# A change to a kernel

A Trainium2 kernel in Tile for eight cores. Each change is traced through the code before it is run; then its result is given, and at the end why.

## The inputs

From the reference program:

~~~python
D_MODEL = 2048
BATCH = 1
SEQ = 512
DEPTH = 1
CHUNK = 64
Q_BLOCK = 128
HEAD_DIM = 64
N_HEADS_DIFF = D_MODEL // (4 * HEAD_DIM)
N_HEADS_SB = D_MODEL // (4 * HEAD_DIM)
N_HEADS_CH = D_MODEL // (4 * HEAD_DIM)
DIFF_WIDTH = N_HEADS_DIFF * 2 * HEAD_DIM
SB_WIDTH = N_HEADS_SB * HEAD_DIM
CH_WIDTH = N_HEADS_CH * HEAD_DIM
MIX_WIDTH = DIFF_WIDTH + SB_WIDTH + CH_WIDTH
QKV_WIDTH = 3 * MIX_WIDTH
LEFT_CHUNKS = 8
BAND = (LEFT_CHUNKS + 1) * CHUNK
MAX_REL = 128
N_REL = (CHUNK - 1) + MAX_REL + 1
D_FF = 5632
CONV_WIDTH = 3
NORM_EPS = 1e-6
SUBLN_EPS = 1e-5
kernel_name = 'hybrid_chunk_causal_diff_sb_band_encoder'
_drawn_inputs = setup_float32
def setup_float32(seed: int = 0) -> dict:
    key = jax.random.key(0)
    ks = jax.random.split(key, 20)
    def nrm(k, shape, scale):
        return jax.random.normal(k, shape, jnp.float32) * scale
    def gain(k, shape):
        return 1.0 + nrm(k, shape, 0.05)
    return {
        'x': nrm(ks[0], (BATCH, SEQ, D_MODEL), 1.0),
        'attn_norm': gain(ks[1], (DEPTH, D_MODEL)),
        'w_qkv': nrm(ks[2], (DEPTH, D_MODEL, QKV_WIDTH), D_MODEL ** -0.5),
        'lambda_q1': nrm(ks[3], (DEPTH, HEAD_DIM), 0.1),
        'lambda_k1': nrm(ks[4], (DEPTH, HEAD_DIM), 0.1),
        'lambda_q2': nrm(ks[5], (DEPTH, HEAD_DIM), 0.1),
        'lambda_k2': nrm(ks[6], (DEPTH, HEAD_DIM), 0.1),
        'diff_subln': gain(ks[7], (DEPTH, 2 * HEAD_DIM)),
        'sb_norm': gain(ks[8], (DEPTH, N_HEADS_SB, HEAD_DIM)),
        'rel_bias': nrm(ks[9], (DEPTH, N_HEADS_CH, N_REL), 0.2),
        'ch_norm': gain(ks[10], (DEPTH, N_HEADS_CH, HEAD_DIM)),
        'w_o': nrm(ks[11], (DEPTH, MIX_WIDTH, D_MODEL), MIX_WIDTH ** -0.5),
        'ffn_norm': gain(ks[12], (DEPTH, D_MODEL)),
        'w_gate': nrm(ks[13], (DEPTH, D_MODEL, D_FF), D_MODEL ** -0.5),
        'w_up': nrm(ks[14], (DEPTH, D_MODEL, D_FF), D_MODEL ** -0.5),
        'conv_w': nrm(ks[15], (DEPTH, CONV_WIDTH, D_FF), CONV_WIDTH ** -0.5),
        'conv_b': nrm(ks[16], (DEPTH, D_FF), 0.02),
        'w_down': nrm(ks[17], (DEPTH, D_FF, D_MODEL), D_FF ** -0.5),
        'final_norm': gain(ks[18], (D_MODEL,)),
    }
def setup_float32(seed=0):
    import zlib
    import numpy as np
    out = dict(_drawn_inputs(seed))
    spreads = {}
    factors = {'lambda_q1': 4.379,
     'lambda_k1': 3.175,
     'lambda_q2': 64.0,
     'sb_norm': 2.939,
     'ch_norm': 2.73,
     'conv_b': 6.856,
     'diff_subln': 4.242,
     'ffn_norm': 3.115}
    for name, (base, spread) in spreads.items():
        noise = np.random.default_rng([zlib.crc32(name.encode()), seed]).standard_normal(out[name].shape)
        drawn = base * np.exp(spread * noise) if base else spread * noise
        out[name] = jnp.asarray(drawn.astype(out[name].dtype))
    for name, factor in factors.items():
        out[name] = (out[name] * factor).astype(out[name].dtype)
    return out
def setup_inputs():
    return {k: jnp.asarray(v).astype(jnp.bfloat16) for k, v in setup_float32(0).items()}
~~~

## The kernel

This version passes the check below. Parts that the changes do not touch are left out, as marked.

~~~python
import numpy as np
import concourse.bass as bass
from concourse import mybir
BF = mybir.dt.bfloat16
F32 = mybir.dt.float32
ACT = mybir.ActivationFunctionType
ALU = mybir.AluOpType
AX = mybir.AxisListType
GROUPS = [list(range(8))]
CORES = ("core_a", "core_b", "hbm")
NEG = -30000.0
def input_shard_spec():
    return {
        "w_o": (None, None, CORES),
        "w_gate": (None, None, CORES),
        "w_up": (None, None, CORES),
        "w_down": (None, None, CORES),
        "conv_w": (None, None, CORES),
        "conv_b": (None, CORES),
        "sb_norm": (None, CORES, None),
        "ch_norm": (None, CORES, None),
        "rel_bias": (None, CORES, None),
# ... lines 23 to 25 left out
def _alibi_table():
    p = np.arange(128)[:, None]
    j = np.arange(512)[None, :]
    dist = np.abs(p - j + 384).astype(np.float32)
    tab = np.stack([-(2.0 ** (-(h + 1))) * dist for h in range(8)]).astype(np.float32)
    mask = (j - 384) // 64 > p // 64
    tab = np.where(mask[None], np.float32(NEG), tab)
    return tab.reshape(8 * 128, 512)
class Timeline:
    def __init__(self):
        self.busy = []
# ... lines 37 to 47 left out
def interleave(chains, banks, start, hop=0.2):
    now, free, events = start, banks, {}
    engines = {e: Timeline() for e in "VAP"}
    live = [[g, start, next(g)] for g in chains]
    while live:
        moved = True
        while moved:
            moved = False
            for c in list(live):
                while c[2] is not None and c[2][0] != "burst":
                    kind, arg = c[2][0], c[2][1]
                    if kind == "wait":
                        if arg not in events:
                            break
                        c[1] = max(c[1], events[arg])
                    elif kind == "take":
                        spare = c[2][3] if len(c[2]) > 2 and c[2][2] not in events else 0
                        if free < arg + spare or c[1] > now:
                            break
                        free -= arg
                        c[1] = now
                    elif kind == "give":
                        free += arg
                    elif kind == "set":
                        events[arg] = c[1] + (c[2][2] if len(c[2]) > 2 else 0.0)
                    elif kind == "at":
                        c[1] = max(c[1], arg)
                    elif kind == "ops":
                        last = None
                        for e, d in arg:
                            c[1] = engines[e].reserve(c[1] + (hop if e != last else 0.0), d)
                            last = e
                        c[1] += hop
                    c[2] = next(c[0], None)
                    moved = True
                if c[2] is None:
                    live.remove(c)
        if not live:
            break
        ready = [c for c in live if c[2][0] == "burst"]
        c = next((c for c in ready if c[1] <= now), None)
        if c is None:
            later = [c[1] for c in live if c[2][0] == "burst" or c[2][0] == "take" and c[1] > now]
            assert later, [c[2] for c in live]
            now = min(later)
            continue
        now = max(now, c[1]) + c[2][1]
        c[1] = now
        c[2] = next(c[0], None)
        if c[2] is None:
            live.remove(c)
def kernel(tc, ins, outs):
    nc = tc.nc
    PE, DVE, SC, PL, SP = nc.tensor, nc.vector, nc.scalar, nc.gpsimd, nc.sync
    out = outs[0][0]
    x = ins["x"][0]
    alibi_dram = nc.inline_tensor(_alibi_table(), name="alibi_table")
    relrow_dram = nc.dram_tensor("relrow_scratch", [1, 640], BF)
    SC.preload_act_table_set("natural_log_exp_and_others")
    P = tc.sbuf_pool(name="persist", bufs=1)
    pp = P.__enter__()
    psA_cm = tc.psum_pool(name="ps", bufs=1)
    ps = psA_cm.__enter__()
    def bank(shape, dt=F32, name="pb"):
        return ps.tile(shape, dt, tag="bank", bufs=8, name=name)
    wo = pp.tile([128, 16, 256], BF, name="wo")
    wgu = pp.tile([128, 16, 1408], BF, name="wgu")
    wd = pp.tile([128, 8, 5, 256], BF, name="wd")
    wd6 = pp.tile([128, 4, 256], BF, name="wd6")
    ygd = [pp.tile([128, 8, 256], BF, name=f"ygd{h}") for h in range(2)]
    ygs = [pp.tile([128, 8, 256], BF, name=f"ygs{h}") for h in range(2)]
    xg = [[pp.tile([128, 8, 256 + 4 * m], BF, name=f"xg{h}_{m}") for m in range(2)] for h in range(2)]
    x1T = pp.tile([128, 2, 512], BF, name="x1T")
    xsend = [[pp.tile([128, 256 + 4 * m], BF, name=f"xsend{h}_{m}") for m in range(2)] for h in range(2)]
    ph1_cm = tc.sbuf_pool(name="ph1", bufs=1)
    p1 = ph1_cm.__enter__()
    w1 = p1.tile([128, 16, 2, 3, 64], BF, name="w1")
    w2 = p1.tile([128, 16, 3, 128], BF, name="w2")
    wd_flat = wd[:].rearrange("p r t d -> p (r t d)")
    x0 = p1.tile([128, 2, 2048], BF, name="x0")
    xs = [x0[:], wd_flat[:, 0:4096].rearrange("p (b d) -> p b d", b=2)]
    hT = [p1.tile([128, 16, 256], BF, name=f"hT{h}") for h in range(2)]
    xcol = p1.tile([128, 4, 256], BF, name="xcol")
    ones_f = pp.tile([128, 128], F32, name="ones_f")
    DVE.memset(ones_f[:], 1.0)
    ones_b = pp.tile([128, 128], BF, name="ones_b")
    DVE.memset(ones_b[:], 1.0)
    ident = pp.tile([128, 128], BF, name="ident")
    PL.affine_select(out=ident[:], in_=ones_f[:], pattern=[[-1, 128]], compare_op=ALU.is_equal, fill=0.0, base=0, channel_multiplier=1)
    anti = pp.tile([128, 128], BF, name="anti")
    PL.affine_select(out=anti[:], in_=ones_f[:], pattern=[[1, 128]], compare_op=ALU.is_equal, fill=0.0, base=-127, channel_multiplier=1)
    anti96 = pp.tile([96, 96], BF, name="anti96")
    PL.affine_select(out=anti96[:], in_=ones_f[0:96, 0:96], pattern=[[1, 96]], compare_op=ALU.is_equal, fill=0.0, base=-95, channel_multiplier=1)
    nones = pp.tile([128, 128], BF, name="nones")
    DVE.memset(nones[:], -1.0)
    negU = pp.tile([128, 128], BF, name="negU")
    PL.affine_select(out=negU[:], in_=nones[:], pattern=[[-1, 128]], compare_op=ALU.is_ge, fill=0.0, base=0, channel_multiplier=1)
    ones_d = pp.tile([128, 128], BF, name="ones_d")
    DVE.memset(ones_d[:], 1.0 / 128)
    ones_s = pp.tile([128, 128], BF, name="ones_s")
    DVE.memset(ones_s[:], 0.0)
    DVE.memset(ones_s[0:64, 0:64], 1.0 / 64)
    DVE.memset(ones_s[64:128, 64:128], 1.0 / 64)
    onec = pp.tile([128, 1], BF, name="onec")
    DVE.memset(onec[:], 1.0)
    nhalf = pp.tile([128, 2], F32, name="nhalf")
    DVE.memset(nhalf[:], -0.5)
    eps6 = pp.tile([128, 1], F32, name="eps6")
    DVE.memset(eps6[:], 1e-6)
    eps5 = pp.tile([128, 1], F32, name="eps5")
    DVE.memset(eps5[:], 1e-5)
    relrow = pp.tile([1, 640], BF, name="relrow")
    DVE.memset(relrow[:], 1.0)
    def load_x(h, c, n=512):
        SP.dma_start(
            out=xs[h][:, :, c * n:(c + 1) * n],
            in_=x[h * 256:(h + 1) * 256, c * n:(c + 1) * n].rearrange("(b p) d -> p b d", p=128),
        )
    wq = ins["w_qkv"][0]
    wq1 = wq[:, 3072:6144].rearrange("(k p) (s c) -> p k s c", p=128, c=512)
    wq2 = wq[:, 0:3072].rearrange("(k p) (s c) -> p k s c", p=128, c=1024)
    def load_w1(c):
        for k in range(4 * c, 4 * c + 4):
            SP.dma_start(out=w1[:, k].rearrange("p t s c -> p (t s) c"), in_=wq1[:, k, :, bass.ds(pid * 64, 64)])
    def load_w2(c):
        for k in range(4 * c, 4 * c + 4):
            SP.dma_start(out=w2[:, k], in_=wq2[:, k, :, bass.ds(pid * 128, 128)])
    lamv = pp.tile([128, 4, 64], BF, name="lamv")
    alibi = pp.tile([128, 512], BF, name="alibi")
    prow = pp.tile([6, 128], BF, name="prow")
    DVE.memset(prow[:], 0.0)
    prow2 = pp.tile([24, 128], BF, name="prow2")
    DVE.memset(prow2[:], 0.0)
    gfin = pp.tile([128, 256], BF, name="gfin")
    grow = pp.tile([16, 128], BF, name="grow")
    relb = pp.tile([2, 96], BF, name="relb")
    load_x(0, 0, 256)
    load_x(0, 1, 256)
    for c in range(1, 4):
        load_x(0, c)
    SC.dma_start(out=grow[:], in_=ins["attn_norm"][0].rearrange("(k p) -> k p", p=128))
    SC.dma_start(out=relb[:], in_=ins["rel_bias"][0, 0].rearrange("(a p) -> a p", p=96))
    load_x(1, 0)
    pid = SP.partition_id()
    for c in range(4):
        load_w1(c)
    load_x(1, 1)
    for c in range(4):
# ... lines 196 to 198 left out
    gcol_f = pp.tile([128, 16], F32, name="gcol_f")
    def gains():
        gcol_p = bank([128, 16], BF, name="gcol_p")
        PE.transpose(gcol_p[:], grow[:], ident[0:16, 0:16])
        DVE.tensor_copy(gcol_f[:], gcol_p[:])
    def cw(j, t, m):
        c = 6 + 5 * j + t if t < 5 else 26 + j
        return prm[0:m, c:c + 1]
    prm = pp.tile([128, 32], F32, name="prm")
    neglam = pp.tile([128, 1], F32, name="neglam")
    gy_f = pp.tile([128, 2], F32, name="gy_f")
    gffn_f = prm[:, 4:6]
    def lambda_column(after):
        lam2 = pp.tile([128, 2, 64], F32, name="lam2")
        d = DVE.tensor_tensor(lam2[:], lamv[:, 0:4:2, :], lamv[:, 1:4:2, :], ALU.mult)
        tc.add_manual_dep(d.ins, after.ins.name, mybir.DependencyInfo(mybir.DependencyClass.Sync, mybir.DependencyReason.DATA), reason="order")
        lams = pp.tile([128, 2], F32, name="lams")
        DVE.tensor_reduce(lams[:], lam2[:], AX.X, ALU.add)
        lame = pp.tile([128, 2], F32, name="lame")
        SC.activation(lame[:], lams[:], ACT.Exp)
        DVE.tensor_tensor(neglam[:], lame[:, 1:2], lame[:, 0:1], ALU.subtract)
        DVE.tensor_scalar(neglam[:], neglam[:], -0.2, None, ALU.add)
    def load_parameters():
        SC.dma_start(out=prow[2:3, :], in_=ins["diff_subln"][0:1, :])
        SC.dma_start(out=prow[3:4, 0:64], in_=ins["sb_norm"][0, 0:1, :])
        SC.dma_start(out=prow[3:4, 64:128], in_=ins["ch_norm"][0, 0:1, :])
        SC.dma_start(out=prow[4:6, :], in_=ins["ffn_norm"][0].rearrange("(a p) -> a p", p=128))
        for i, n in enumerate(("lambda_q1", "lambda_k1", "lambda_q2", "lambda_k2")):
            PL.dma_start(out=lamv[:, i, :], in_=ins[n][0:1, :].broadcast_to([128, 64]))
    def load_conv():
        for j in range(4):
            cv = ins["conv_w"][0, j, :] if j < 3 else ins["conv_b"][0, :]
            SP.dma_start(out=prow2[5 * j:5 * j + 5, :], in_=cv[0:640].rearrange("(t p) -> t p", p=128))
        SP.dma_start(out=prow2[20:23, 0:64], in_=ins["conv_w"][0, :, 640:704])
        SP.dma_start(out=prow2[23:24, 0:64], in_=ins["conv_b"][0:1, 640:704])
        SP.dma_start(out=gfin[:], in_=ins["final_norm"].rearrange("(o d) -> o d", o=1).broadcast_to([128, 256]))
    def parameters():
        prm_p = bank([128, 8], BF, name="prm_p")
        PE.transpose(prm_p[:, 0:6], prow[:], ident[0:6, 0:6])
        DVE.tensor_copy(prm[:, 0:6], prm_p[:, 0:6])
        DVE.tensor_scalar(gy_f[:, 0:1], prm[:, 2:3], 0.8, None, ALU.mult)
        DVE.tensor_copy(gy_f[:, 1:2], prm[:, 3:4])
    def conv_parameters():
        cv_p = bank([128, 24], BF, name="cv_p")
        PE.transpose(cv_p[:], prow2[:], ident[0:24, 0:24])
        DVE.tensor_copy(prm[:, 6:30], cv_p[:])
    qbc = p1.tile([128, 2, 512], BF, name="qbc")
    qa = p1.tile([128, 2, 512], BF, name="qa")
    for q in (qbc, qa):
        DVE.memset(q[64:128, 0, :], 0.0)
        DVE.memset(q[0:64, 1, :], 0.0)
    kbc = p1.tile([128, 512], BF, name="kbc")
    ka = p1.tile([128, 512], BF, name="ka")
    vbc = p1.tile([128, 4, 2, 64], BF, name="vbc")
    va = p1.tile([128, 4, 128], BF, name="va")
    rb2 = [pp.tile([128, 256], F32, name=f"rb{h}") for h in range(2)]
    rst = [p1.tile([128, 2], F32, name=f"rst{h}") for h in range(2)]
    def broadcast_rows(pool, r, dst):
        rh = pool.tile([128, 2], BF, name="rh", tag="rh", bufs=2)
        DVE.tensor_copy(rh[:], r[:])
        parts = pool.tile([128, 2, 2], F32, name="rpt", tag="rpt", bufs=2)
        DVE.tensor_copy(parts[:, 0, :], rh[:])
        DVE.tensor_tensor(parts[:, 1, :], r[:], rh[:], ALU.subtract)
        dg = pool.tile([128, 2, 2, 128], BF, name="dgr", tag="dgr", bufs=1)
        for l in range(2):
            for b in range(2):
                DVE.tensor_scalar(dg[:, l, b, :], ident[:], parts[:, l, b:b + 1], None, ALU.mult)
        def finish():
            rp = bank([128, 256], name="rp")
            for l in range(2):
                PE.matmul(rp[:], ones_b[:], dg[:, l].rearrange("p b c -> p (b c)"), start=l == 0, stop=l == 1)
            DVE.tensor_copy(dst[:], rp[:])
        return finish
    ssq = [p1.tile([128, 2, 4], F32, name=f"ssq{h}") for h in range(2)]
    def square_x(h, cs, c):
        for b in range(2):
            SC.activation(wd_flat[:, 4096:4096 + 2048][:, cs], xs[h][:, b, cs], ACT.Square, accum_out=ssq[h][:, b, c:c + 1])
    def rms_x(h, n):
        lg = p1.tile([128, 2], F32, name=f"lg{h}")
        if n > 1:
            DVE.tensor_reduce(lg[:], ssq[h][:, :, 0:n], AX.X, ALU.add)
            src = lg
        else:
            src = ssq[h][:, :, 0]
        SC.activation(lg[:], src if n == 1 else lg[:], ACT.Ln, scale=1.0 / 2048, bias=eps6[:])
        SC.activation(rst[h][:], lg[:], ACT.Exp, scale=-0.5)
    def transpose_chunk(h, c):
        tp = bank([128, 4, 256], BF, name="tp")
        for j in range(4):
            for b in range(2):
                PE.transpose(tp[:, j, b * 128:(b + 1) * 128], xs[h][:, b, (4 * c + j) * 128:(4 * c + j + 1) * 128], ident[:])
        return tp
    def evac_chunk(h, c, tp):
        if (h, c) in ((0, 1), (1, 2)):
            for j in range(4):
                SC.activation(hT[h][:, 4 * c + j, :], tp[:, j, :], ACT.Copy, scale=gcol_f[:, 4 * c + j:4 * c + j + 1])
        else:
            DVE.tensor_tensor(hT[h][:, 4 * c:4 * c + 4, :], tp[:], gcol_f[:, 4 * c:4 * c + 4].unsqueeze(2).broadcast_to([128, 4, 256]), ALU.mult)
    def qk_steps(h, g, ks, qk):
        for k in ks:
            if g == 1:
                lq, lk = (w1[:, k, t, 0:2].rearrange("p s c -> p (s c)") for t in range(2))
            else:
                lq, lk = w2[:, k, 0, :], w2[:, k, 1, :]
            st, sp = k == 0, k == 15
            PE.matmul(qk[:, 0, :], lq, hT[h][:, k, :], start=st, stop=sp, skip_group_check=True)
            last = PE.matmul(qk[:, 1, :], lk, hT[h][:, k, :], start=False, stop=sp, skip_group_check=True)
        return last
    def v_steps(h, g, ks, vv):
        for k in ks:
            rv = w1[:, k, :, 2, :] if g == 1 else w2[:, k, 2, :]
            for b in range(2):
                PE.matmul(vv[:, 2 * h + b, :], hT[h][:, k, b * 128:(b + 1) * 128], rv, start=k == 0 and b == 0 and h == 0, stop=k == 15, skip_group_check=True)
# ... lines 312 to 329 left out
    def qkv_tiles():
        return bank([128, 2, 256], name="qk")
    def v_tile():
        return bank([128, 4, 128], name="vv")
    def band_table():
        relc = pp.tile([96, 2], BF, name="relc")
        relc_p = bank([96, 2], BF, name="relc_p")
        PE.transpose(relc_p[:], relb[:], ident[0:2, 0:2])
        DVE.tensor_copy(relc[:], relc_p[:])
        return lambda: band_finish(relc)
    def band_finish(relc):
# ... lines 341 to 346 left out
        PL.dma_start(out=relrow_dram[:, :], in_=relrow[:])
        band = pp.tile([128, 512], BF, name="band")
        src = relrow_dram[0:1, 0:512]
        PL.dma_start(out=band[:], in_=bass.AP(src.tensor, src.offset, [[1, 128], [1, 512]]))
        PL.memset(band[64:128, 448:512], NEG)
        return band
    def pv(oT, rows, cols, lhs, rhs, first):
        PE.matmul(oT[rows, 0, cols], lhs, rhs, start=first, stop=True, skip_group_check=True)
    def stick_breaking(h, oT):
        blocks = [(0, 256), (1, 128)] if h == 0 else [(0, 256), (1, 256), (2, 256), (3, 128)]
        tiles = [blocks[i:i + 2] for i in range(0, len(blocks), 2)]
        where = {}
        zs, sps, aas = [], [], []
        def diag_off(kb):
            return where[kb][1] + (128 if kb == 2 * h + 1 and where[kb][2] == 256 else 0)
        def mask(t, kb):
            d = t[:, diag_off(kb):diag_off(kb) + 128]
            PL.affine_select(out=d, in_=d, pattern=[[1, 128]], compare_op=ALU.is_gt, fill=0.0, base=0, channel_multiplier=-1)
        def scores():
            for ti, bl in enumerate(tiles):
                W = sum(w for _, w in bl)
# ... lines 368 to 374 left out
            for ti, bl in enumerate(tiles):
                W = sum(w for _, w in bl)
                e = p1.tile([128, 512], F32, name="sbe", tag="sbe", bufs=3)
# ... lines 378 to 385 left out
        def suffix():
# ... lines 387 to 392 left out
            for ti, bl in enumerate(tiles):
                W = sum(w for _, w in bl)
# ... lines 395 to 399 left out
        def values():
            for n, (kb, w) in enumerate(blocks):
                ti, off, _ = where[kb]
                pv(oT, slice(0, 64), slice(256 - w, 256), vbc[:, kb, 0, :], aas[ti][:, off:off + w], n == 0)
        return scores, suffix, values
    def softmax_block(i, maps, table, flipm, kk, name):
        W = (i + 1) * 128
        nm = len(maps)
        negm = p1.tile([128, 2], F32, name=name + "m", tag=name + "m", bufs=2)
        ls = p1.tile([128, 2], F32, name=name + "l", tag=name + "l", bufs=2)
        e = p1.tile([128, nm, 512], BF, name=name + "e", tag=name + "e", bufs=2)
# ... lines 411 to 417 left out
        dg = p1.tile([128, 2, 128], BF, name=name + "d", tag=name + "d", bufs=2)
        pts = p1.tile([128, 512], BF, name=name + "p", tag=name + "p", bufs=2)
        def scores():
# ... lines 421 to 426 left out
            if joint:
                DVE.tensor_reduce(negm[:, 0:nm], tiles[0][0][:], AX.X, ALU.max, negate=True)
            for m in range(nm):
                s, j = tiles[m]
                SC.activation(e[:, m, :W], s[:, j, :], ACT.Exp, bias=negm[:, m:m + 1], accum_out=ls[:, m:m + 1])
            rl = p1.tile([128, 2], F32, name=name + "r", tag=name + "r", bufs=2)
            DVE.reciprocal(rl[:, 0:nm], ls[:, 0:nm])
            if nm == 2:
                DVE.tensor_tensor(rl[:, 1:2], rl[:, 1:2], neglam[:], ALU.mult)
            for m in range(nm):
                DVE.tensor_scalar(dg[:, m, :], ident[:], rl[:, m:m + 1], None, ALU.mult)
        def normalise():
            first = True
            for kb in range(i + 1):
                for m in range(nm):
                    PE.matmul(pt[:, kb * 128:(kb + 1) * 128], e[:, m, kb * 128:(kb + 1) * 128], dg[:, m, :], start=first, stop=True, skip_group_check=True)
                    first = False
            if nm == 2:
                DVE.tensor_copy(pts[:, :W], pt)
            else:
                SC.activation(pts[:, :W], pt, ACT.Copy)
        return scores, normalise, pts
    def attention_block(i, oT, started, diff):
        if diff:
# ... lines 451 to 453 left out
        def values():
            cols = slice((i % 2) * 128, (i % 2) * 128 + 128)
            for kb in range(i + 1):
                w = pts[:, kb * 128:(kb + 1) * 128]
                if diff:
                    pv(oT, slice(0, 128), cols, va[:, kb, :], w, not started)
                else:
                    pv(oT, slice(64, 128), cols, vbc[:, kb, 1, :], w, not started)
                started.append(1)
        return scores, normalise, values
    def head_norm(oT, ones, eps, g, ysend):
        sq = p1.tile([128, 256], BF, name="sq", tag="sq", bufs=2)
        SC.activation(sq[:], oT[:, 0, :], ACT.Square)
        def finish():
            ss = oT[:, 1, :]
            PE.matmul(ss, ones[:], sq[:], start=False, stop=True, skip_group_check=True)
            r = p1.tile([128, 256], F32, name="rr", tag="rr", bufs=1)
            SC.activation(r[:], ss, ACT.Ln, bias=eps[:])
            SC.activation(r[:], r[:], ACT.Exp, scale=-0.5)
            DVE.scalar_tensor_tensor(ysend[:], oT[:, 0, :], g, r[:], ALU.mult, ALU.mult)
        return finish
    korder = list(range(0, 16, 2)) + list(range(1, 16, 2))
    vshared = {}
    def ffn_steps(h, t, gu, ns):
        first = None
        for n in ns:
            k = korder[n]
            xk = xg[h][k % 2][:, k // 2, 0:256]
            if t < 5:
                for i in range(2):
                    d = PE.matmul(gu[:, i, :], wgu[:, k, i * 768 + t * 128:i * 768 + (t + 1) * 128], xk, start=n == 0 and i == 0, stop=n == 15, skip_group_check=True)
            else:
                d = PE.matmul(gu[:, 0, :], wgu[:, k, 640:768], xk, start=n == 0, stop=n == 15)
            first = first or d
        return first
    def ffn_matmul(h, t):
        gu = bank([128, 2, 256], name="gu")
        first = ffn_steps(h, t, gu, range(16))
        tc.add_manual_dep(first.ins, vshared["last"].ins.name, mybir.DependencyInfo(mybir.DependencyClass.NoSync, mybir.DependencyReason.DATA), reason="order")
        return gu
    def rms_x1(h, pool):
        st = pool.tile([128, 2], F32, name="st", tag="st", bufs=2)
        DVE.tensor_reduce(st[:], xg[h][1][:, :, 256:260].rearrange("p r (l b) -> p b r l", b=2), AX.XY, ALU.add)
        DVE.tensor_scalar(st[:], st[:], 1.0 / 2048, 1e-6, ALU.mult, ALU.add)
        PL.tensor_tensor(st[:], st[:], nhalf[:], ALU.pow)
        return broadcast_rows(pool, st, rb2[h])
    ys_d = [p1.tile([128, 256], BF, name=f"ysd{h}") for h in range(2)]
    ys_s = [p1.tile([128, 256], BF, name=f"yss{h}") for h in range(2)]
    with tc.collective(replica_groups=GROUPS, shared_outs=[t[:] for t in ygd + ygs + xg[0] + xg[1]], sems=8) as cc:
        def send(dst, src, sem):
            inc = cc.remote_dma_broadcast_einops(dst[:], src[:], remote_sem=sem, repeat="R p f -> S p R f")
            cc.wait_inc(sem, inc, acquire=[dst[:]])
        class OutProj:
            def __init__(self, h):
                self.h = h
                self.sq = p1.tile([128, 2, 256], BF, name="sqx", tag="sqx", bufs=1)
                self.xo = [bank([128, 2, 256], name="xo") for _ in range(2)]
            def residual(self, m):
                for b in range(2):
                    PE.matmul(self.xo[m][:, 0, b * 128:(b + 1) * 128], xcol[:, 2 * self.h + b, m * 128:(m + 1) * 128], ident[:], start=b == 0, stop=False, skip_group_check=True)
            def heads(self, m, diff, rs):
                src, base = (ygd, 0) if diff else (ygs, 8)
                for r in rs:
                    PE.matmul(self.xo[m][:, 0, :], wo[:, base + r, m * 128:(m + 1) * 128], src[self.h][:, r, :], start=False, stop=diff and r == 7, skip_group_check=True)
            def done(self, m):
                h, xo = self.h, self.xo[m][:, 0, :]
                DVE.tensor_scalar(xsend[h][m][:, 0:256], xo, gffn_f[:, m:m + 1], None, ALU.mult)
                if m == 0:
                    send(xg[h][0], xsend[h][0], cc.sems[4 + 2 * h])
                SC.activation(self.sq[:, m, :], xo, ACT.Square)
                SC.activation(x1T[:, m, h * 256:h * 256 + 256], xo, ACT.Copy)
            def sumsq(self):
                h = self.h
                s1 = self.xo[0][:, 1, 0:2]
                for m in range(2):
                    for b in range(2):
                        self.last = PE.matmul(s1[:, b:b + 1], self.sq[:, m, b * 128:(b + 1) * 128], onec[:], start=False, stop=m == 1, skip_group_check=True)
                DVE.tensor_copy(xsend[h][1][:, 256:258], s1)
                DVE.tensor_tensor(xsend[h][1][:, 258:260], s1, xsend[h][1][:, 256:258], ALU.subtract)
                send(xg[h][1], xsend[h][1], cc.sems[5 + 2 * h])
        qk1, qk3, vv1 = qkv_tiles(), qkv_tiles(), v_tile()
        with tc.manual_schedule(engines={mybir.EngineType.PE, mybir.EngineType.DVE, mybir.EngineType.Activation, mybir.EngineType.Pool}):
            def qkv1(h, c):
                ks = range(4 * c, 4 * c + 4)
                qk_steps(h, 1, ks, (qk1, qk3)[h])
                v_steps(h, 1, ks, vv1)
# ... lines 540 to 553 left out
            load_parameters()
            pid_g = PL.partition_id()
            PL.dma_start(out=alibi[:], in_=alibi_dram[bass.ds(pid_g * 128, 128), :])
            qkv1(0, 0)
            evac_chunk(1, 0, tp)
# ... lines 559 to 566 left out
        def pace(d, n=5):
            if len(paced) >= n:
                tc.add_manual_dep(d.ins, paced[-n].ins.name, mybir.DependencyInfo(mybir.DependencyClass.Sync, mybir.DependencyReason.DATA), reason="pace")
            paced.append(d)
        SP.dma_start(out=xcol[:], in_=x[:, bass.ds(pid * 256, 256)].rearrange("(b p) d -> p b d", p=128))
        wo_d = ins["w_o"][0]
        SP.dma_start(out=wo[:, 0:8, :], in_=wo_d[0:1024, :].rearrange("(r p) d -> p r d", p=128))
        SP.dma_start(out=wo[0:64, 8:16, :], in_=wo_d[1024:1536, :].rearrange("(r p) d -> p r d", p=64))
        SP.dma_start(out=wo[64:128, 8:16, :], in_=wo_d[1536:2048, :].rearrange("(r p) d -> p r d", p=64))
        load_conv()
        for lo, hi in ((0, 384), (384, 704)):
            for c in range(8):
                rows, ks = slice(c * 256, (c + 1) * 256), slice(2 * c, 2 * c + 2)
                for name, off, e in (("w_gate", 0, hi), ("w_up", 768, min(hi, 640))):
                    pace(SP.dma_start(out=wgu[:, ks, off + lo:off + e], in_=ins[name][0, rows, lo:e].rearrange("(k p) f -> p k f", p=128)))
                if lo:
                    pace(SP.dma_start(out=wgu[:, ks, 704:768], in_=ins["w_up"][0, rows, 640:704].rearrange("(k p) f -> p k f", p=128)))
        oTs, oTd, gus = {}, {}, {}
        starts = {("s", 0): [], ("s", 1): [], ("d", 0): [], ("d", 1): []}
        def sb_chain(h):
            nz = h + 1
            yield "wait", f"q{h}"
            if h:
                yield "wait", "sb0"
            yield "take", nz + 1, "oTd0", 2 * h
            oTs[h] = bank([128, 2, 256], name="oTs")
            scores, suffix, values = stick_breaking(h, oTs[h])
            yield "set", f"oTs{h}"
            yield "burst", 0.2 * nz
            scores()
            for d in (0.0, 0.12)[:nz][::-1]:
                yield "ops", [("V", 0.47 + d), ("A", 0.82 + 2 * d), ("V", 0.47 + d)]
            yield "ops", [("P", 0.5)]
            yield "burst", 0.4 * nz
            suffix()
            yield "ops", [("A", 0.4 * nz), ("P", 0.5)]
            yield "burst", 0.3 * nz
            values()
            yield "give", nz
            yield "set", f"sb{h}"
        def softmax_chain(i, diff):
            h = i // 2
            nb = 2 if diff and i >= 2 else 1
            yield "wait", f"qa{h}" if diff else f"oTs{h}"
            if not diff and i >= 2:
                yield "wait", f"c{i - 2}"
            if diff and i % 2:
                yield "wait", f"oTd{h}"
            yield "take", nb + (diff and i % 2 == 0), "oTd0", 0 if h == 0 else 2
            if diff and i % 2 == 0:
                oTd[h] = bank([128, 2, 256], name="oTd")
                yield "set", f"oTd{h}"
            oT = oTd[h] if diff else oTs[h]
            scores, normalise, values = attention_block(i, oT, starts["d" if diff else "s", h], diff)
            yield "burst", (0.14 * (i + 1)) * (1 + diff)
            scores()
            red, ex = 0.07 + 0.13 * (i + 1), 0.23 + 0.105 * (i + 1)
            if diff:
                yield "ops", [("V", 2 * red), ("A", 2 * ex), ("V", 0.5)]
            else:
                yield "ops", [("V", red), ("A", ex), ("V", 0.25)]
            yield "burst", 0.066 * (i + 1) * (1 + diff)
            normalise()
            yield "ops", [("V" if diff else "A", red)]
            yield "burst", 0.066 * (i + 1)
            values()
            yield "give", nb
            yield "set", f"{'d' if diff else 'c'}{i}"
        def norm_chain(h, diff):
            for e in (["prm", f"d{2 * h}", f"d{2 * h + 1}"] if diff else ["prm", f"sb{h}", f"c{2 * h}", f"c{2 * h + 1}"]):
                yield "wait", e
            if diff:
                f = head_norm(oTd[h], ones_d, eps5, gy_f[:, 0:1], ys_d[h])
            else:
                f = head_norm(oTs[h], ones_s, eps6, gy_f[:, 1:2], ys_s[h])
            yield "ops", [("A", 0.26)]
            yield "burst", 0.14
            f()
            yield "ops", [("A", 0.7), ("V", 0.4)]
            if diff:
                send(ygd[h], ys_d[h], cc.sems[2 * h + 1])
            else:
                send(ygs[h], ys_s[h], cc.sems[2 * h])
            yield "set", f"yg{'d' if diff else 's'}{h}", 3.4
            yield "give", 1
        def qkv_chain(h):
            if h == 0:
                vshared[0] = v_tile()
            else:
                yield "wait", "qkv0"
                yield "take", 1
            qk, vv = qkv_tiles(), vshared[0]
            for k in range(16):
                yield "at", 17.0 + 0.65 * k
                yield "burst", 0.4
                d = qk_steps(h, 2, [k], qk)
                if h == 0 and k == 8:
                    lambda_column(d)
                v_steps(h, 2, [k], vv)
            qkv_evac(h, 2, qk, vv)
            yield "set", f"qkv{h}"
            yield "ops", [("A", 0.5), ("V", 1.1)]
            yield "set", f"qa{h}"
            yield "give", 1 + h
        def out_chain(h):
            if h:
                yield "wait", "x1T0"
            yield "wait", f"ygs{h}"
            yield "take", 2
            o = OutProj(h)
            for m in range(2):
                yield "burst", 0.14
                o.residual(m)
                for j in range(2):
                    yield "burst", 0.53
                    o.heads(m, False, range(4 * j, 4 * j + 4))
            yield "wait", f"ygd{h}"
            for m in range(2):
                for j in range(2):
                    yield "burst", 0.53
                    o.heads(m, True, range(4 * j, 4 * j + 4))
                o.done(m)
                if m == 0:
                    yield "set", f"x{h}_0", 4.0
            yield "set", f"x1T{h}"
            yield "ops", [("A", 0.52)]
            yield "burst", 0.06
            o.sumsq()
            vshared["last"] = o.last
            yield "ops", [("V", 0.6)]
            yield "set", f"x{h}_1", 3.4
            yield "give", 2
        def ffn_chain(t):
            yield "wait", "x0_0"
            yield "take", 1
            yield "at", 46.0 if t < 3 else 57.0
            gus[t] = bank([128, 2, 256], name="gu")
            for n in range(16):
                if n == 8:
                    yield "wait", "x0_1"
                yield "burst", 0.27
                ffn_steps(0, t, gus[t], [n])
        def rms_chain():
            yield "wait", "x0_1"
            yield "take", 2
            f = rms_x1(0, p1)
# ... lines 713 to 718 left out
        def first_chain():
            arrive = (0.0, 17.3, 27.5, 28.3)
            for c in range(4):
                if c:
                    yield "at", arrive[c]
                    yield "take", 1
                    yield "burst", 0.95
                    evac_chunk(1, c, transpose_chunk(1, c))
                    yield "ops", [("A", 1.44)] if c == 2 else [("V", 1.14)]
                    yield "give", 1
                    for k in range(4 * c, 4 * c + 4):
                        yield "burst", 0.4
                        qk_steps(1, 1, [k], qk3)
                        v_steps(1, 1, [k], vv1)
                        if k % 4 == 1:
                            yield "ops", [("A", 1.22)]
                            square_x(1, slice(c * 512, (c + 1) * 512), c)
                            if c == 3:
                                rms_x(1, 4)
                                rows = broadcast_rows(p1, rst[1], rb2[1])
            yield "ops", [("V", 0.6)]
            yield "take", 1
            yield "burst", 0.27
            rows()
            yield "give", 1
            qkv_evac(1, 1, qk3, vv1)
            yield "ops", [("V", 1.8)]
            yield "set", "q1"
            yield "give", 2
        def start_chain():
            yield "ops", [("V", 1.0)]
            yield "set", "q0"
            yield "at", 20.0
            yield "take", 1
            yield "burst", 0.13
            parameters()
            yield "ops", [("V", 0.3)]
            yield "give", 1
            yield "set", "prm"
        chains = [rms_chain(), norm_chain(0, False), norm_chain(0, True),
                  sb_chain(0), softmax_chain(0, False), softmax_chain(1, False),
                  softmax_chain(0, True), softmax_chain(1, True),
                  start_chain(), qkv_chain(0),
                  norm_chain(1, False), norm_chain(1, True), sb_chain(1), softmax_chain(2, False), softmax_chain(3, False),
                  first_chain(), out_chain(0), softmax_chain(2, True), softmax_chain(3, True), qkv_chain(1),
                  out_chain(1), ffn_chain(0), ffn_chain(1), ffn_chain(2), ffn_chain(3)]
        with tc.manual_schedule(engines={mybir.EngineType.PE, mybir.EngineType.Activation}):
            interleave(chains, 4, 17.0)
        wdd = ins["w_down"][0].rearrange("(r f) d -> r f d", r=8)
        for r in range(8):
            pace(SP.dma_start(out=wd[:, r], in_=wdd[r, 0:640, :].rearrange("(t p) d -> p t d", p=128)), 2)
        for o in range(2):
            pace(SP.dma_start(out=wd6[o * 64:o * 64 + 64], in_=wdd[o:8:2, 640:704, :].rearrange("r p d -> p r d")), 2)
    ph1_cm.__exit__(None, None, None)
    ph2_cm = tc.sbuf_pool(name="ph2", bufs=1, reuse_waits="tile")
    p2 = ph2_cm.__enter__()
    actg = [[p2.tile([128, 8, 256], BF, name=f"ag{h}_{t}") for t in range(6)] for h in range(2)]
    og = [p2.tile([128, 8, 258], BF, name=f"og{i}") for i in range(4)]
    with tc.collective(replica_groups=GROUPS, shared_outs=[t[:] for a in actg for t in a[:5]] + [a[5][0:64] for a in actg] + [t[:] for t in og], sems=16) as cc:
        def send2(dst, src, sem):
            inc = cc.remote_dma_broadcast_einops(dst[:], src[:], remote_sem=sem, repeat="R p f -> S p R f")
            cc.wait_inc(sem, inc, acquire=[dst[:]])
        halo = [p2.tile([128, 2], BF, name=f"halo{t}") for t in range(6)]
        def ffn_act(h, t, gu):
            m = 128 if t < 5 else 64
            g = p2.tile([128, 2, 258], BF, name="gs", tag="gs", bufs=3)
            if h == 0:
                DVE.memset(g[0:m, 0, 0:2], 0.0)
            else:
                DVE.tensor_copy(g[0:m, 0, 0:2], halo[t][0:m, :])
            if t < 5:
                DVE.tensor_tensor(g[:, :, 2:258], gu[:], rb2[h][:].unsqueeze(1).broadcast_to([128, 2, 256]), ALU.mult)
            else:
                DVE.tensor_tensor(g[0:64, 0, 2:258], gu[0:64, 0, :], rb2[h][0:64], ALU.mult)
                DVE.tensor_tensor(g[0:64, 1, 2:258], gu[64:128, 0, :], rb2[h][64:128], ALU.mult)
            if h == 0:
                DVE.tensor_copy(halo[t][0:m, :], g[0:m, 0, 256:258])
            c = p2.tile([128, 256], BF, name="cs", tag="cs", bufs=3)
            DVE.tensor_scalar(c[0:m], g[0:m, 0, 2:258], cw(2, t, m), None, ALU.mult)
            DVE.scalar_tensor_tensor(c[0:m], g[0:m, 0, 1:257], cw(1, t, m), c[0:m], ALU.mult, ALU.add)
            DVE.scalar_tensor_tensor(c[0:m], g[0:m, 0, 0:256], cw(0, t, m), c[0:m], ALU.mult, ALU.add)
            s = p2.tile([128, 256], BF, name="ss", tag="ss", bufs=3)
            SC.activation(s[0:m], c[0:m], ACT.Silu, bias=cw(3, t, m))
            a = p2.tile([128, 256], BF, name="as", tag="as", bufs=6)
            DVE.tensor_tensor(a[0:m], s[0:m], g[0:m, 1, 2:258], ALU.mult)
            send2(actg[h][t][0:m], a[0:m], cc.sems[h * 6 + t])
            if t == 5:
                SP.dma_start(out=actg[h][5][64:128, 0:8:2, :], in_=actg[h][5][0:64, 1:8:2, :])
        def down_tile(i):
            h, b = i // 2, i % 2
            cs = slice(b * 128, b * 128 + 128)
            dn = bank([128, 256], name="dn")
            first = True
            for t in range(5):
                for r in range(8):
                    PE.matmul(dn[:], actg[h][t][:, r, cs], wd[:, r, t, :], start=first, stop=False)
                    first = False
            for m in range(2):
                PE.matmul(dn[:, m * 128:(m + 1) * 128], x1T[:, m, i * 128:(i + 1) * 128], ident[:], start=False, stop=False, skip_group_check=True)
            for r in range(4):
                PE.matmul(dn[:], actg[h][5][:, 2 * r, cs], wd6[:, r, :], start=False, stop=r == 3)
            os_ = p2.tile([128, 258], BF, name="os", tag="os", bufs=2)
            jk = p2.tile([128, 256], BF, name="jk", tag="jk", bufs=2)
            sf = p2.tile([128, 1], F32, name="sf", tag="sf", bufs=2)
            SC.activation(jk[:], dn[:], ACT.Square, accum_out=sf[:])
            DVE.tensor_tensor(os_[:, 0:256], dn[:], gfin[:], ALU.mult)
            DVE.tensor_copy(os_[:, 256:257], sf[:])
            DVE.tensor_tensor(os_[:, 257:258], sf[:], os_[:, 256:257], ALU.subtract)
            send2(og[i], os_, cc.sems[12 + i])
        def final_tile(i):
            st = p2.tile([128, 1], F32, name="fst", tag="fst", bufs=2)
            DVE.tensor_reduce(st[:], og[i][:, :, 256:258], AX.XY, ALU.add)
            DVE.tensor_scalar(st[:], st[:], 1.0 / 2048, 1e-6, ALU.mult, ALU.add)
            PL.tensor_tensor(st[:], st[:], nhalf[:, 0:1], ALU.pow)
            o = p2.tile([128, 8, 256], BF, name="fo", tag="fo", bufs=2)
            for n, (a, b) in enumerate(((0, 3), (3, 6), (6, 8))):
                if n == 2:
                    SC.activation(o[:, a:b, :], og[i][:, a:b, 0:256], ACT.Copy, scale=st[:])
                else:
                    DVE.tensor_scalar(o[:, a:b, :], og[i][:, a:b, 0:256], st[:], None, ALU.mult)
                SP.dma_start(out=out[i * 128:(i + 1) * 128, a * 256:b * 256], in_=o[:, a:b, :].rearrange("p r d -> p (r d)"))
        with tc.manual_schedule():
            tiles = [(h, t) for h in range(2) for t in range(6)]
            gus = [gus[t] for t in range(4)]
            for n, ht in enumerate(tiles):
                if n == 2:
                    finish_rms = rms_x1(1, p2)
                if n == 3:
                    finish_rms()
                if n + 4 < len(tiles):
                    gus.append(ffn_matmul(*tiles[n + 4]))
                ffn_act(*ht, gus[n])
            for i in range(4):
                down_tile(i)
                if i:
                    final_tile(i - 1)
            final_tile(3)
    ph2_cm.__exit__(None, None, None)
    psA_cm.__exit__(None, None, None)
    P.__exit__(None, None, None)
~~~

## The check

Each version is built for the chip and then run in the instruction-level simulator with its race detector on. The run must end, and the outputs must be finite and agree with the reference within bounds. A version can fail by a data race, a semaphore race, a deadlock, NaN or inf, wrong values, a read of memory that it has not written, or a refusal by the build. The simulator fills memory that was never written with NaN and refuses most reads of bytes that still belong to an earlier tile. Tile gives a tile its slot at its first write; tiles of one tag take their slots in the order in which the code first writes them, while other ready work may be reordered; a deadlock over slots is found when the kernel is built.

## Change 1, to the kernel above

~~~diff
--- before.py
+++ after.py
@@ -150,8 +150,6 @@
     DVE.memset(ones_s[64:128, 64:128], 1.0 / 64)
     onec = pp.tile([128, 1], BF, name="onec")
     DVE.memset(onec[:], 1.0)
-    nhalf = pp.tile([128, 2], F32, name="nhalf")
-    DVE.memset(nhalf[:], -0.5)
     eps6 = pp.tile([128, 1], F32, name="eps6")
     DVE.memset(eps6[:], 1e-6)
     eps5 = pp.tile([128, 1], F32, name="eps5")
@@ -183,10 +181,10 @@
     relb = pp.tile([2, 96], BF, name="relb")
     load_x(0, 0, 256)
     load_x(0, 1, 256)
+    SP.dma_start(out=grow[:], in_=ins["attn_norm"][0].rearrange("(k p) -> k p", p=128))
     for c in range(1, 4):
         load_x(0, c)
-    SC.dma_start(out=grow[:], in_=ins["attn_norm"][0].rearrange("(k p) -> k p", p=128))
-    SC.dma_start(out=relb[:], in_=ins["rel_bias"][0, 0].rearrange("(a p) -> a p", p=96))
+    SP.dma_start(out=relb[:], in_=ins["rel_bias"][0, 0].rearrange("(a p) -> a p", p=96))
     load_x(1, 0)
     pid = SP.partition_id()
     for c in range(4):
@@ -207,7 +205,8 @@
     prm = pp.tile([128, 32], F32, name="prm")
     neglam = pp.tile([128, 1], F32, name="neglam")
     gy_f = pp.tile([128, 2], F32, name="gy_f")
-    gffn_f = prm[:, 4:6]
+    gffn_f = pp.tile([128, 2], F32, name="gffn_f")
+    gfin_f = pp.tile([128, 256], F32, name="gfin_f")
     def lambda_column(after):
         lam2 = pp.tile([128, 2, 64], F32, name="lam2")
         d = DVE.tensor_tensor(lam2[:], lamv[:, 0:4:2, :], lamv[:, 1:4:2, :], ALU.mult)
@@ -238,10 +237,12 @@
         DVE.tensor_copy(prm[:, 0:6], prm_p[:, 0:6])
         DVE.tensor_scalar(gy_f[:, 0:1], prm[:, 2:3], 0.8, None, ALU.mult)
         DVE.tensor_copy(gy_f[:, 1:2], prm[:, 3:4])
+        DVE.tensor_scalar(gffn_f[:], prm[:, 4:6], 2048.0 ** 0.5, None, ALU.mult)
     def conv_parameters():
         cv_p = bank([128, 24], BF, name="cv_p")
         PE.transpose(cv_p[:], prow2[:], ident[0:24, 0:24])
         DVE.tensor_copy(prm[:, 6:30], cv_p[:])
+        DVE.tensor_scalar(gfin_f[:], gfin[:], 2048.0 ** 0.5, None, ALU.mult)
     qbc = p1.tile([128, 2, 512], BF, name="qbc")
     qa = p1.tile([128, 2, 512], BF, name="qa")
     for q in (qbc, qa):
@@ -493,9 +494,8 @@
         return gu
     def rms_x1(h, pool):
         st = pool.tile([128, 2], F32, name="st", tag="st", bufs=2)
-        DVE.tensor_reduce(st[:], xg[h][1][:, :, 256:260].rearrange("p r (l b) -> p b r l", b=2), AX.XY, ALU.add)
-        DVE.tensor_scalar(st[:], st[:], 1.0 / 2048, 1e-6, ALU.mult, ALU.add)
-        PL.tensor_tensor(st[:], st[:], nhalf[:], ALU.pow)
+        DVE.tensor_reduce(st[:], xg[h][1][:, :, 256:260].bitcast(F32).rearrange("p r b -> p b r"), AX.X, ALU.add)
+        DVE.tensor_scalar(st[:], st[:], 2048e-6, -0.5, ALU.add, ALU.pow)
         return broadcast_rows(pool, st, rb2[h])
     ys_d = [p1.tile([128, 256], BF, name=f"ysd{h}") for h in range(2)]
     ys_s = [p1.tile([128, 256], BF, name=f"yss{h}") for h in range(2)]
@@ -528,8 +528,7 @@
                 for m in range(2):
                     for b in range(2):
                         self.last = PE.matmul(s1[:, b:b + 1], self.sq[:, m, b * 128:(b + 1) * 128], onec[:], start=False, stop=m == 1, skip_group_check=True)
-                DVE.tensor_copy(xsend[h][1][:, 256:258], s1)
-                DVE.tensor_tensor(xsend[h][1][:, 258:260], s1, xsend[h][1][:, 256:258], ALU.subtract)
+                DVE.tensor_copy(xsend[h][1][:, 256:260].bitcast(F32), s1)
                 send(xg[h][1], xsend[h][1], cc.sems[5 + 2 * h])
         qk1, qk3, vv1 = qkv_tiles(), qkv_tiles(), v_tile()
         with tc.manual_schedule(engines={mybir.EngineType.PE, mybir.EngineType.DVE, mybir.EngineType.Activation, mybir.EngineType.Pool}):
@@ -697,7 +696,7 @@
             yield "set", f"x{h}_1", 3.4
             yield "give", 2
         def ffn_chain(t):
-            yield "wait", "x0_0"
+            yield "wait", "x0_0" if t < 4 else "d3"
             yield "take", 1
             yield "at", 46.0 if t < 3 else 57.0
             gus[t] = bank([128, 2, 256], name="gu")
@@ -761,7 +760,7 @@
                   start_chain(), qkv_chain(0),
                   norm_chain(1, False), norm_chain(1, True), sb_chain(1), softmax_chain(2, False), softmax_chain(3, False),
                   first_chain(), out_chain(0), softmax_chain(2, True), softmax_chain(3, True), qkv_chain(1),
-                  out_chain(1), ffn_chain(0), ffn_chain(1), ffn_chain(2), ffn_chain(3)]
+                  out_chain(1), ffn_chain(0), ffn_chain(1), ffn_chain(2), ffn_chain(3), ffn_chain(4)]
         with tc.manual_schedule(engines={mybir.EngineType.PE, mybir.EngineType.Activation}):
             interleave(chains, 4, 17.0)
         wdd = ins["w_down"][0].rearrange("(r f) d -> r f d", r=8)
@@ -817,19 +816,17 @@
                 PE.matmul(dn[:, m * 128:(m + 1) * 128], x1T[:, m, i * 128:(i + 1) * 128], ident[:], start=False, stop=False, skip_group_check=True)
             for r in range(4):
                 PE.matmul(dn[:], actg[h][5][:, 2 * r, cs], wd6[:, r, :], start=False, stop=r == 3)
+            return dn
+        def send_tile(i, dn):
             os_ = p2.tile([128, 258], BF, name="os", tag="os", bufs=2)
             jk = p2.tile([128, 256], BF, name="jk", tag="jk", bufs=2)
-            sf = p2.tile([128, 1], F32, name="sf", tag="sf", bufs=2)
-            SC.activation(jk[:], dn[:], ACT.Square, accum_out=sf[:])
-            DVE.tensor_tensor(os_[:, 0:256], dn[:], gfin[:], ALU.mult)
-            DVE.tensor_copy(os_[:, 256:257], sf[:])
-            DVE.tensor_tensor(os_[:, 257:258], sf[:], os_[:, 256:257], ALU.subtract)
+            SC.activation(jk[:], dn[:], ACT.Square, accum_out=os_[:, 256:258].bitcast(F32))
+            DVE.tensor_tensor(os_[:, 0:256], dn[:], gfin_f[:], ALU.mult)
             send2(og[i], os_, cc.sems[12 + i])
         def final_tile(i):
             st = p2.tile([128, 1], F32, name="fst", tag="fst", bufs=2)
-            DVE.tensor_reduce(st[:], og[i][:, :, 256:258], AX.XY, ALU.add)
-            DVE.tensor_scalar(st[:], st[:], 1.0 / 2048, 1e-6, ALU.mult, ALU.add)
-            PL.tensor_tensor(st[:], st[:], nhalf[:, 0:1], ALU.pow)
+            DVE.tensor_reduce(st[:], og[i][:, :, 256:258].bitcast(F32).rearrange("p r o -> p (r o)"), AX.X, ALU.add)
+            DVE.tensor_scalar(st[:], st[:], 2048e-6, -0.5, ALU.add, ALU.pow)
             o = p2.tile([128, 8, 256], BF, name="fo", tag="fo", bufs=2)
             for n, (a, b) in enumerate(((0, 3), (3, 6), (6, 8))):
                 if n == 2:
@@ -839,19 +836,20 @@
                 SP.dma_start(out=out[i * 128:(i + 1) * 128, a * 256:b * 256], in_=o[:, a:b, :].rearrange("p r d -> p (r d)"))
         with tc.manual_schedule():
             tiles = [(h, t) for h in range(2) for t in range(6)]
-            gus = [gus[t] for t in range(4)]
+            gus = [gus[t] for t in range(5)]
             for n, ht in enumerate(tiles):
                 if n == 2:
                     finish_rms = rms_x1(1, p2)
                 if n == 3:
                     finish_rms()
-                if n + 4 < len(tiles):
-                    gus.append(ffn_matmul(*tiles[n + 4]))
+                if n + 5 < len(tiles):
+                    gus.append(ffn_matmul(*tiles[n + 5]))
                 ffn_act(*ht, gus[n])
             for i in range(4):
-                down_tile(i)
+                dn = down_tile(i)
                 if i:
                     final_tile(i - 1)
+                send_tile(i, dn)
             final_tile(3)
     ph2_cm.__exit__(None, None, None)
     psA_cm.__exit__(None, None, None)
~~~

### Trace

**Step 1. The hunks.**
1. `nhalf` goes (persist, [128,2] F32).
2. `grow` and `relb` loads move from the SC queue to SP, among the x loads.
3. `gffn_f` becomes its own [128,2] F32 tile; new `gfin_f` is [128,256] F32.
4. `parameters` writes `gffn_f`; `conv_parameters` writes `gfin_f`; both carry sqrt(2048).
5. `rms_x1`: F32 bitcast of columns 256:260, one reduce, add/pow on DVE.
6. `sumsq`: one F32 copy replaces the high/low pair.
7. `ffn_chain`: t=4 waits for `"d3"`, and joins the chain list.
8. `down_tile` is split; `send_tile` writes its statistic through `accum_out` into `os_`.
9. `final_tile`: bitcast reduce, add/pow.
10. The last loop starts from 5 gu tiles, looks ahead 5, and runs final(i-1) before send(i).

**Step 2. Removed `nhalf`, moved loads.** The printed users of `nhalf` were the two PL pow instructions, both replaced. `grow` and `relb` are each filled by one whole-tile DMA, traced before `gains()` and `band_table()` read them by transpose. A queue change alters timing only; those DMAs read nothing on chip.

**Step 3. Scale algebra.** Old factor: (S/2048+1e-6)^-0.5. New: (S+2048e-6)^-0.5, which is the old divided by sqrt(2048). Is the missing factor supplied once on each path? FFN: `xsend` columns 0:256 use `gffn_f` = g·45.25, then `gu` is multiplied by `rb2`. S comes from `self.sq`, the square of the unscaled `xo`, so the factor is not counted twice. Final: `os_` = dn·`gfin_f`, S is the square of unscaled `dn`, and `o` is `og`·`st`. Both products equal the former ones up to bf16 rounding.

**Step 4. Who writes the new gains first?** `gffn_f` is written in `parameters()`, in `start_chain` at 20.0, before `"set", "prm"`. `done` is reached only after both `yg` events, whose norm chains wait for `"prm"`; so the trace has the write first. `gfin_f` is written in `conv_parameters()`; its call is among left-out lines (rms_chain is partly left out). Its `prow2` rows and `gfin` are loaded by the same `load_conv`, so the place that gives right conv weights also follows the `gfin` load. `send_tile` comes much later.

**Step 5. Bitcast bytes.** `xg[h][1]` rows are 260 bf16 = 520 bytes; column 256 is byte 512, and row r begins at 520r: multiples of 4. 256:260 becomes [8,2] F32, permuted to [2,8], and reduced on X over r into `st` [128,2]. `xsend` 256:260 becomes [128,2], matching `s1`. `og` rows are 516 bytes, step 129 words; 256:258 becomes [8,1], flattened to 8, reduced to [128,1]. `os_` byte 512 is one F32. This meets the Trainium skill's SBUF page, which asks for a start at a multiple of the element size. Sender and receiver share the layout, and the broadcast has bf16 on both sides, so it moves bits without a cast. Low halves of an F32 may look like a bf16 NaN, but no printed compute reads them as bf16: final reads `0:256` and ffn reads `0:256`. Whether a finiteness test looks at the transfer itself is not settled by the lines.

**Step 6. Legality.** `tensor_scalar(st, st, 2048e-6, -0.5, add, pow)` has fp32 SBUF operands and immediates on DVE; the Trainium skill does not say anything specific about pow there. The accumulated outputs are F32, so accumulation precision is kept. ACT writes bytes 512:516 of `os_`, DVE writes 0:512: disjoint, and `send2` reads the whole tile after both. `dn` is read by ACT and DVE from one bank as before the split; Tile orders engine pairs in one bank.

**Step 7. `ffn_chain(4)` omits x0_0.** Can n=0 be traced before `send(xg[0][0], …)`? Then the matmul would read unwritten `xg`. After `"d3"` it still has `"at", 57.0`, and it stands last in the list, so a burst of its own is picked only when no earlier ready chain has one. PE work other than ffn, `rms_chain` and `out_chain(1)` sums: sb 2.7, softmax 2.72+4.78, norms 0.56, qkv 12.8, first 7.92, start 0.13, out(0) 4.58, about 36.2; from 17 that ends near 53 if the PE never idles. `out_chain(0)` needs qkv0 (about 27), d0, d1, norms and a 3.4 delay, roughly 38, and outranks later diff blocks and qkv(1). Its `done(0)` lands in the forties, and the 46.0 start of ffn chains 0 to 2 agrees. So at 57 the send has been traced by a wide margin. The timeline's `reserve` is left out, so this is an estimate. At n=8 the `x0_1` wait remains.

**Step 8. Interleave slots.** Free starts at 4. qkv(0) returns 1, qkv(1) a net 1, first 2: 8 in all. Five ffn tiles never give, leaving 3. After d3 the remaining takers ask at most sb1 3, softmax 1, out(1) 2, rms 2. sb1 with 3: `oTd1` is returned by its norm without another take, and out(0) returns 2 without another. out(1) and rms need 2 of 3. No holder waits on a take that five gu tiles make impossible, so `assert later` is not met on this count.

**Step 9. Last loop.** n=0: gu 0-4 live, tile 5 is the sixth bank. n=1: tile 0's readers are issued, live 1-6. n=2: live 2-7. n=3: live 3-7, `rp` is the sixth, then tile 8. At n=6 the lookahead reaches tile 11, live 6-11. Tile 6 (h=1) is now multiplied at n=1, before `rms_x1(1)`; it needs `xg[1]`, sent in out(1). `rb2[1]` is finished at n=3, first used by ffn_act at n=6. Wgu columns for t=4 are 512:640 and 1280:1408, both loaded by the lo=384 pass.

**Step 10. Tail order.** i=0: down 0, send 0. i=1: down 1, final 0, send 1. final 0 waits on every core's send 0, which precedes it on every core. i=3: final 2, send 3, then final 3. No core's send i waits on another's send i.

**Step 11. Space.** Persist, printed tiles at 32-byte padding: 112832 for the large tiles plus about 11.9 KB gives 124704. ph2: 49152+16512+192+3168+1536+1536+3072+1088+1024+64+8192+1216 = 86752. Together 211456, under about 212,800 by about 1,300. ph1 shows 84736, with some stick-breaking lines left out, so its total is not certain from the print; net growth is 1024 bytes. This is the open doubt.

**Step 12. Weighing.** No certain fault came out. The riskiest new access is the t=4 read of `xg[0][0]` without `x0_0`, closed by `"at", 46.0 if t < 3 else 57.0` and last place in the list. Remaining doubts are space in ph1 and bit patterns in bf16 transfers. The forecast is a pass.

Verdict before the run: it passes the check (chance of passing: 77 in 100).

### Result

The version produced NaN or inf.

~~~text
concourse.bass_interp.WorkerFailure: Worker process crashed during simulation: 2 (exit code 1), 7 (exit code 1), 8 (exit code 1)
Worker 2 raised bass_rust.NonfiniteError: xsend0_1_115 has 1 nan elements, 0.0030048076923076925%
(The other workers' errors are in this exception's `raised`, and on stderr.)
~~~

## Trying a fix

The message names one NaN in `xsend0_1`, which is `xsend[0][1]`. Its 0.0030048% is one element of 128 × 260 = 33280. `sumsq` writes an F32 over columns 256:260, then `send` reads `src[:]` as bf16. Columns 256 and 258 are the low halves of finite sums, and such arbitrary bits can form a bf16 NaN. Step 5 saw these patterns but left the transfer unsettled. The line that set it off is `DVE.tensor_copy(xsend[h][1][:, 256:260].bitcast(F32), s1)`. `os_[:, 256:258].bitcast(F32)` repeats the slip before `send2`. This repair is to make every transferred bf16 a number while keeping F32 precision. High and remainder parts do that; relabelling the transfer would only change how its bits are inspected. Both reductions must then add the parts again.

~~~diff
--- before.py
+++ after.py
@@ -495,5 +495,5 @@
     def rms_x1(h, pool):
         st = pool.tile([128, 2], F32, name="st", tag="st", bufs=2)
-        DVE.tensor_reduce(st[:], xg[h][1][:, :, 256:260].bitcast(F32).rearrange("p r b -> p b r"), AX.X, ALU.add)
+        DVE.tensor_reduce(st[:], xg[h][1][:, :, 256:260].rearrange("p r (l b) -> p b r l", b=2), AX.XY, ALU.add)
         DVE.tensor_scalar(st[:], st[:], 2048e-6, -0.5, ALU.add, ALU.pow)
         return broadcast_rows(pool, st, rb2[h])
@@ -529,5 +529,6 @@
                     for b in range(2):
                         self.last = PE.matmul(s1[:, b:b + 1], self.sq[:, m, b * 128:(b + 1) * 128], onec[:], start=False, stop=m == 1, skip_group_check=True)
-                DVE.tensor_copy(xsend[h][1][:, 256:260].bitcast(F32), s1)
+                DVE.tensor_copy(xsend[h][1][:, 256:258], s1)
+                DVE.tensor_tensor(xsend[h][1][:, 258:260], s1, xsend[h][1][:, 256:258], ALU.subtract)
                 send(xg[h][1], xsend[h][1], cc.sems[5 + 2 * h])
         qk1, qk3, vv1 = qkv_tiles(), qkv_tiles(), v_tile()
@@ -821,10 +822,13 @@
             os_ = p2.tile([128, 258], BF, name="os", tag="os", bufs=2)
             jk = p2.tile([128, 256], BF, name="jk", tag="jk", bufs=2)
-            SC.activation(jk[:], dn[:], ACT.Square, accum_out=os_[:, 256:258].bitcast(F32))
+            sf = p2.tile([128, 1], F32, name="sf", tag="sf", bufs=2)
+            SC.activation(jk[:], dn[:], ACT.Square, accum_out=sf[:])
             DVE.tensor_tensor(os_[:, 0:256], dn[:], gfin_f[:], ALU.mult)
+            DVE.tensor_copy(os_[:, 256:257], sf[:])
+            DVE.tensor_tensor(os_[:, 257:258], sf[:], os_[:, 256:257], ALU.subtract)
             send2(og[i], os_, cc.sems[12 + i])
         def final_tile(i):
             st = p2.tile([128, 1], F32, name="fst", tag="fst", bufs=2)
-            DVE.tensor_reduce(st[:], og[i][:, :, 256:258].bitcast(F32).rearrange("p r o -> p (r o)"), AX.X, ALU.add)
+            DVE.tensor_reduce(st[:], og[i][:, :, 256:258], AX.XY, ALU.add)
             DVE.tensor_scalar(st[:], st[:], 2048e-6, -0.5, ALU.add, ALU.pow)
             o = p2.tile([128, 8, 256], BF, name="fo", tag="fo", bufs=2)
~~~

Every statistic now travels as a rounded bf16 and a bf16 remainder, both numbers, and each receiver sums both parts. The layouts match those of the passing kernel. The two `sf` slots add 64 bytes, taking step 11's ph2 estimate to 86816 and its total to 211520, below about 212,800. The gain scaling, DVE power and five-tile lookahead stay; a fault in those later parts could still have been hidden, which is the main remaining risk. Chance of passing: 88 in 100.

The patched version stopped with an error in the simulator.

~~~text
concourse.bass_interp.WorkerFailure: Worker process crashed during simulation: 2 (exit code 1), 3 (exit code 1), 4 (exit code 1), 5 (exit code 1), 7 (exit code 1), 8 (exit code 1)
Worker 2 raised NotImplementedError: DVE TensorScalarPtr wait:S[DVE_88]>=105 out=[dt.float32@st_1298_set:[[2, 128], [1, 2]]] in=[dt.float32@st_1298_set:[[2, 128], [1, 2]], 0.002048, -0.5] op0=AluOpType.add reverse0=False op1=AluOpType.pow reverse1=False apply_transpose=False is_tensor_scalar_addr=False is_scalar_tensor_tensor=False is_tensor_tensor_scan=False negate_second_output=False  update:S[DVE_88]++1 layer=timed_kernel: pow has no VectorE implementation on trn2 (neuron-cc rejects it); use GpSimd
(The other workers' errors are in this exception's `raised`, and on stderr.)
~~~

### A second try, on top of the first

The NaN in `xsend0_1` no longer shows; a second fault that it hid does. Worker 2 reached a DVE `TensorScalarPtr` on `st_1298` with two F32 columns per partition, so this is `rms_x1`, where `st` is [128, 2]. The message says that `pow` has no VectorE implementation on trn2 and points to GpSimd. Its operands, 0.002048 and -0.5, come from the changed line `DVE.tensor_scalar(st[:], st[:], 2048e-6, -0.5, ALU.add, ALU.pow)`. `final_tile` holds the same line for its [128, 1] `st`. A repair must keep the add of 2048e-6 and do both powers on Pool. The passing kernel's `PL.tensor_tensor` with `nhalf` is a form the run has accepted, so `nhalf` and its memset return too. The scaled gains still supply sqrt(2048).

~~~diff
--- before.py
+++ after.py
@@ -151,4 +151,6 @@
     onec = pp.tile([128, 1], BF, name="onec")
     DVE.memset(onec[:], 1.0)
+    nhalf = pp.tile([128, 2], F32, name="nhalf")
+    DVE.memset(nhalf[:], -0.5)
     eps6 = pp.tile([128, 1], F32, name="eps6")
     DVE.memset(eps6[:], 1e-6)
@@ -496,5 +498,6 @@
         st = pool.tile([128, 2], F32, name="st", tag="st", bufs=2)
         DVE.tensor_reduce(st[:], xg[h][1][:, :, 256:260].rearrange("p r (l b) -> p b r l", b=2), AX.XY, ALU.add)
-        DVE.tensor_scalar(st[:], st[:], 2048e-6, -0.5, ALU.add, ALU.pow)
+        DVE.tensor_scalar(st[:], st[:], 2048e-6, None, ALU.add)
+        PL.tensor_tensor(st[:], st[:], nhalf[:], ALU.pow)
         return broadcast_rows(pool, st, rb2[h])
     ys_d = [p1.tile([128, 256], BF, name=f"ysd{h}") for h in range(2)]
@@ -831,5 +834,6 @@
             st = p2.tile([128, 1], F32, name="fst", tag="fst", bufs=2)
             DVE.tensor_reduce(st[:], og[i][:, :, 256:258], AX.XY, ALU.add)
-            DVE.tensor_scalar(st[:], st[:], 2048e-6, -0.5, ALU.add, ALU.pow)
+            DVE.tensor_scalar(st[:], st[:], 2048e-6, None, ALU.add)
+            PL.tensor_tensor(st[:], st[:], nhalf[:, 0:1], ALU.pow)
             o = p2.tile([128, 8, 256], BF, name="fo", tag="fo", bufs=2)
             for n, (a, b) in enumerate(((0, 3), (3, 6), (6, 8))):
~~~

No DVE instruction carries `pow` any more, and the two Pool powers match the passing kernel's in shape, operands and place. `st` holds S + 0.002048, so its inverse root pairs with the scaled gains. `nhalf` takes 32 more bytes, making the estimate beside ph2 211552 of about 212,800; ph1's total stays unknown, though growth is small. The phase-two order with five early tiles has not yet run to its end, a modest remaining risk. Chance of passing: 90 in 100.

The patched version passed the check.

The run confirms the combined patch; it was not run on a chip. The first part of the patch makes every sent element a bf16 number, which the check demands, and the second takes an operation off an engine that lacks it. Together they give up the single F32 copy, the direct accumulator output and the one-instruction add and power. The `os_` hunk was never tested alone. "keeping F32 precision" is false: two bf16 parts carry about 16 significant bits. "do both powers on Pool" is no must: printed `head_norm` takes an inverse root by Ln and Exp on ScalarE.

## Why change 1 failed

The element count fits the whole tile read as bf16, and finiteness is judged on what is read, in the dtype of the view; the copy only writes these columns, so the broadcast, which reads `src[:]` with no bitcast, tripped the test. A low half with all eight exponent bits set and a nonzero mantissa reads as a bf16 NaN: 254 of 65536 patterns, about 0.99 per tile of 256 sums if low halves are roughly uniform. Before the change a rounded value and its remainder, both true bf16 numbers, protected these columns.

Only the checker objects to the first fault, and by the printed lines a chip would carry the sums intact: the Trainium skill's DMA page makes an ordinary DMA a plain copy, and the failing version's printed reads of those columns go through `bitcast(F32)`.

The second rule comes from the later message: on trn2 a power is not a VectorE operation, and the compiler rejects it there. Before the change both powers ran on GpSimd.

The trace in hindsight. Step 5 met the first fault and let it go: "Low halves of an F32 may look like a bf16 NaN, but no printed compute reads them as bf16", then "Whether a finiteness test looks at the transfer itself is not settled by the lines." It left the test of the tile itself open, although the check as stated lists NaN or inf without limiting it to the outputs.

The odds were never counted. `xsend[h][1]` holds 256 F32 sums per core, for two h and eight cores: about sixteen NaN patterns expected over the run, before the `os_` tiles. The bitcast and the send's read through a bf16 view were both printed.

Step 6 let the second fault pass. It checked dtypes, memory and immediates, but not whether DVE has the operation; that both removed powers stood on PL was a printed hint.

Step 12 ranked the `xg[0][0]` read as riskiest and put bit patterns last. The early ffn tile, the lookahead and the tail order were kept, and the patched version passed with them. Step 11's open space doubt did not stop the build.

To carry over. When a change bitcasts part of a bf16 tile to F32 to carry raw sums, count how many low halves can read as bf16 NaN or inf wherever the tile is read through a bf16 view, since the finiteness check uses the dtype of the view. When it also moves an operation to another engine, ask first whether that engine has the operation; legal dtypes and immediates do not show it.
